# A change to a kernel

A Trainium2 kernel in Tile for eight cores. Each change is traced through the code before it is run; then its result is given, and at the end why.

## The inputs

From the reference program:

~~~python
D_MODEL = 1024
BATCH = 1
SEQ = 256
DEPTH = 2
CHUNK = 64
D_MIX = D_MODEL
POOL_WINDOWS = (2, 4, 8, 16)
N_POOL_GROUPS = len(POOL_WINDOWS)
D_POOL = D_MIX // 4
POOL_GC = D_POOL // N_POOL_GROUPS
D_SGU = D_MIX // 2
SGU_HEADS = 4
SGU_HD = D_SGU // SGU_HEADS
SGU_BLOCK = 128
D_CONV = D_MIX - D_POOL - D_SGU
CONV_W = 3
D_IN = D_POOL + 2 * D_SGU + 3 * D_CONV
SPLITS = (D_POOL, D_POOL + D_SGU, D_POOL + 2 * D_SGU, D_POOL + 2 * D_SGU + D_CONV, D_POOL + 2 * D_SGU + 2 * D_CONV)
D_FF = (7 * D_MODEL) // 2
N_EXPERTS = 8
TOP_K = 2
N_DENSE = (DEPTH + 1) // 2
N_MOE = DEPTH // 2
EPS = 1e-6
kernel_name = "hybrid_pool_sgu_shortconv_moe"
_drawn_inputs = setup_float32
def setup_float32(seed: int = 0) -> dict:
    key = jax.random.key(0)
    ks = jax.random.split(key, 24)
    def nrm(k, shape, scale):
        return jax.random.normal(k, shape, jnp.float32) * scale
    return {
        "x": nrm(ks[0], (BATCH, SEQ, D_MODEL), 1.0),
        "norm1_g": 1.0 + nrm(ks[1], (DEPTH, D_MODEL), 0.05),
        "w_in": nrm(ks[2], (DEPTH, D_MODEL, D_IN), D_MODEL ** -0.5),
        "pool_w": nrm(ks[3], (DEPTH, N_POOL_GROUPS, POOL_GC, POOL_GC), POOL_GC ** -0.5),
        "pool_scale": 1.0 + nrm(ks[4], (DEPTH, D_POOL), 0.1),
        "sgu_ln_g": 1.0 + nrm(ks[5], (DEPTH, D_SGU), 0.05),
        "sgu_ln_b": nrm(ks[6], (DEPTH, D_SGU), 0.02),
        "sgu_w": nrm(ks[7], (DEPTH, SGU_HEADS, SGU_BLOCK, SGU_BLOCK), SGU_BLOCK ** -0.5),
        "sgu_b": 1.0 + nrm(ks[8], (DEPTH, SGU_HEADS, SGU_BLOCK), 0.05),
        "conv_w": nrm(ks[9], (DEPTH, CONV_W, D_CONV), CONV_W ** -0.5),
        "group_g": 1.0 + nrm(ks[10], (DEPTH, D_MIX), 0.05),
        "w_out": nrm(ks[11], (DEPTH, D_MIX, D_MODEL), D_MIX ** -0.5),
        "norm2_g": 1.0 + nrm(ks[12], (DEPTH, D_MODEL), 0.05),
        "ffn_w_gate": nrm(ks[13], (N_DENSE, D_MODEL, D_FF), D_MODEL ** -0.5),
        "ffn_w_up": nrm(ks[14], (N_DENSE, D_MODEL, D_FF), D_MODEL ** -0.5),
        "ffn_w_down": nrm(ks[15], (N_DENSE, D_FF, D_MODEL), D_FF ** -0.5),
        "router_w": nrm(ks[16], (N_MOE, D_MODEL, N_EXPERTS), D_MODEL ** -0.5),
        "router_b": nrm(ks[17], (N_MOE, N_EXPERTS), 0.01),
        "moe_w_gate": nrm(ks[18], (N_MOE, N_EXPERTS, D_MODEL, D_FF), D_MODEL ** -0.5),
        "moe_w_up": nrm(ks[19], (N_MOE, N_EXPERTS, D_MODEL, D_FF), D_MODEL ** -0.5),
        "moe_w_down": nrm(ks[20], (N_MOE, N_EXPERTS, D_FF, D_MODEL), D_FF ** -0.5),
        "final_g": 1.0 + nrm(ks[21], (D_MODEL,), 0.05),
    }
def setup_float32(seed=0):
    import zlib
    import numpy as np
    out = dict(_drawn_inputs(seed))
    spreads = {}
    factors = {'sgu_ln_b': 3.386, 'router_b': 4.577}
    for name, (base, spread) in spreads.items():
        noise = np.random.default_rng([zlib.crc32(name.encode()), seed]).standard_normal(out[name].shape)
        drawn = base * np.exp(spread * noise) if base else spread * noise
        out[name] = __import__('jax').numpy.asarray(drawn.astype(out[name].dtype))
    for name, factor in factors.items():
        out[name] = (out[name] * factor).astype(out[name].dtype)
    return out
def setup_inputs():
    return {k: jnp.asarray(v).astype(jnp.bfloat16) for k, v in setup_float32(0).items()}
~~~

## The kernel

This version passes the check below. Parts that the changes do not touch are left out, as marked.

~~~python
import contextlib
import numpy as np
import ml_dtypes
import concourse.bass as bass
from concourse import mybir
G = [list(range(8))]
BF = mybir.dt.bfloat16
F32 = mybir.dt.float32
U32 = mybir.dt.uint32
AF = mybir.ActivationFunctionType
OP = mybir.AluOpType
EPS = 1e-6
CAP = 88
DEPTH = 3
DEEP = 6
FINE = 6
OVERFLOW = True
C8 = ("core_a", "core_b", "hbm")
C4 = ("core_a", "core_b")
def input_shard_spec():
    return {
        "pool_w": (None, C4, None, "hbm"),
        "pool_scale": (None, C8),
        "sgu_ln_g": (None, C8),
        "sgu_ln_b": (None, C8),
        "sgu_w": (None, C4, None, None),
        "sgu_b": (None, C4, None),
        "conv_w": (None, None, C8),
        "w_out": (None, None, C8),
        "norm2_g": (None, C8),
        "final_g": (C8,),
        "ffn_w_gate": (None, None, C8),
        "ffn_w_up": (None, None, C8),
        "ffn_w_down": (None, C8, None),
        "router_w": (None, C8, None),
        "moe_w_gate": (None, C8, None, None),
        "moe_w_up": (None, C8, None, None),
        "moe_w_down": (None, C8, None, None),
    }
def _tables():
    bf = ml_dtypes.bfloat16
    ident = np.eye(128, dtype=np.float32)
    ustrict = np.triu(np.ones((128, 128), np.float32), 1)
    ones = np.ones((128, 128), np.float32)
    ind3 = np.zeros((128, 4), np.float32)
    ind3[0:64, 0] = 1
# ... lines 47 to 56 left out
    iota = np.tile(np.arange(CAP, dtype=np.float32)[None], (128, 1))
    cb = np.concatenate([ident, ustrict, ones, ind3, ind24, ind8, iota], axis=1).astype(bf)
    band = np.zeros((8, 256, 256), np.float32)
    for c in range(8):
        w = 2 ** (c // 2 + 1)
        for i in range(256):
            lo = max(0, i - w + 1)
            band[c, lo:i + 1, i] = 1.0 / (i + 1 - lo)
            band[c, i, i] -= 1.0
# ... lines 66 to 69 left out
def kernel(tc, ins, outs):
# ... lines 71 to 76 left out
    NCH = 7
    FC = 512
    NCB = 644 + CAP
    NR = (256 + CAP - 1) // CAP - 1
    state = {"bulk": [], "depth": DEPTH}
    def bulk(o, s):
        d = nc.sync.dma_start(out=o, in_=s)
        if len(state["bulk"]) >= state["depth"]:
            tc.add_manual_dep(d.ins, state["bulk"][-state["depth"]].ins.name,
                              mybir.DependencyInfo(mybir.DependencyClass.Sync, mybir.DependencyReason.DATA),
                              reason="pace")
        state["bulk"].append(d)
    with contextlib.ExitStack() as es:
        P = es.enter_context(tc.sbuf_pool(name="persist", bufs=1))
        PS = es.enter_context(tc.psum_pool(name="pps", bufs=1))
        cnt = [0]
        def ps(shape, dt=F32, tag="ps"):
            cnt[0] += 1
            return PS.tile(shape, dt, name=f"ps{cnt[0]}", tag=tag, bufs=4)
        def pt_(shape, dt, name):
            return P.tile(shape, dt, name=name)
# ... lines 98 to 102 left out
        wd = [pt_([128, 4, 1024], BF, f"wd{i}") for i in range(6)]
        def load_chunk(i, gu=True, dn=True, fine=False):
            st = 1 if fine else 2
            for (t, src) in ((wg[i], "moe_w_gate"), (wu[i], "moe_w_up")) if gu else ():
                v = ins[src][0, 0].rearrange("(k p) f -> p k f", p=128)
                for k in range(0, 8, st):
                    bulk(t[:, k:k + st, :], v[:, k:k + st, i * FC:(i + 1) * FC])
            if not dn:
                return
            v = ins["moe_w_down"][0, 0].rearrange("(k p) f -> p k f", p=128)
            for k in range(4):
                for c in range(0, 1024, 512 * st):
                    bulk(wd[i][:, k, c:c + 512 * st], v[:, i * 4 + k, c:c + 512 * st])
        def carve(t, off, shape):
            n = int(np.prod(shape[1:]))
            v = t[:].rearrange("p a b -> p (a b)")[0:shape[0], off:off + n]
            if len(shape) == 3:
                v = v.rearrange("p (a b) -> p a b", a=shape[1])
            return v
        cb = pt_([128, 128], BF, "cb")
        cx = pt_([128, NCB - 128], BF, "cx")
        ident, ustrict, ones, ind3 = cb[:, 0:128], cx[:, 0:128], cx[:, 128:256], cx[:, 256:259]
        fi = pt_([128, 256 + CAP], F32, "fi")
        ind24, ind8, iota = fi[:, 0:128], fi[:, 128:256], fi[:, 256:256 + CAP]
        identf = pt_([128, 128], F32, "identf")
        bandt = pt_([128, 514], BF, "bandt")
        band = bandt[:, 0:512].rearrange("p (t i) -> p t i", t=2)
        pidt = pt_([128, 1], F32, "pidt")
        fgb = pt_([128, 128], BF, "fgb")
        rbb = pt_([128, 8], BF, "rbb")
        rw = pt_([128, 8], BF, "rw")
# ... lines 134 to 136 left out
        bufA = pt_([128, 8, 256], BF, "bufA")
        bufB = pt_([128, 8, 260], BF, "bufB")
        yrv = pt_([CAP, 8, 128], BF, "yrv")
        po = pt_([128, 8, 2, 128], BF, "po")
        lgr = pt_([128, 8, 2, 9], F32, "lgr")
        x3p = pt_([128, 256], F32, "x3p")
        R4 = "p r (t f) -> p r t f"
        yag = [bufA[:], bufA[:]]
        far = bufA[:]
        mo_recv = bufA[:].rearrange(R4, t=2)
        ob = bufA[:].rearrange("p r f -> p (r f)").rearrange("p (t d) -> p t d", t=2)
        xag = [bufB[:, :, 0:256], bufB[:, :, 0:256]]
        htok = bufB[:, :, 0:256].rearrange(R4, t=2)
        fin = bufB[:, :, 0:256].rearrange(R4, t=2)
        finss = bufB[:, :, 256:260].bitcast(F32)
        fs = po[:].rearrange("p r t f -> p r (t f)")
        pre = tc.sbuf_pool(name="pre", bufs=1)
        S = pre.__enter__()
        def sb(shape, dt, name, tag=None):
            return S.tile(shape, dt, name=name, tag=tag or name)
        W = [carve(wg[4], 0, [128, 8, 320]), carve(wd[4], 0, [128, 8, 320])]
# ... lines 158 to 165 left out
        def load_win(l):
            w = ins["w_in"][l].rearrange("(k p) c -> p k c", p=128)
            nc.sync.dma_start(out=W[l][:, :, 160:224], in_=w[:, :, bass.ds(pid * 64 + 768, 64)])
            nc.sync.dma_start(out=W[l][:, :, 224:288], in_=w[:, :, bass.ds((pid // 2) * 64, 64)])
            nc.sync.dma_start(out=W[l][:, :, 96:128], in_=w[:, :, bass.ds(pid * 32 + 1536, 32)])
            nc.sync.dma_start(out=W[l][:, :, 128:160], in_=w[:, :, bass.ds(pid * 32 + 1792, 32)])
            nc.sync.dma_start(out=W[l][:, :, 64:96], in_=w[:, :, bass.ds(pid * 32 + 1280, 32)])
            nc.sync.dma_start(out=W[l][:, :, 0:64], in_=w[:, :, bass.ds(pid * 64 + 256, 64)])
        def load_wo(l):
            w = ins["w_out"][l]
            nc.sync.dma_start(out=wo[l][0:64, :, :], in_=w[256:768, :].rearrange("(r p) c -> p r c", p=64))
            nc.sync.dma_start(out=wo[l][64:96, :, :], in_=w[0:256, :].rearrange("(r p) c -> p r c", p=32))
            nc.sync.dma_start(out=wo[l][96:128, :, :], in_=w[768:1024, :].rearrange("(r p) c -> p r c", p=32))
        sguw = sb([128, 2, 128], BF, "sguw")
        lnb = sb([128, 2, 64], BF, "lnb")
# ... lines 181 to 185 left out
        nc.scalar.dma_start(out=cb[:], in_=cb_d[:, 0:128])
        nc.sync.dma_start(out=xt[:, 0, :], in_=xv[:, 0, :])
        nc.scalar.dma_start(out=xt[:, 1, :], in_=xv[:, 1, :])
        load_win(0)
        nc.sync.dma_start(out=cx[:], in_=cb_d[:, 128:NCB])
        nc.sync.dma_start(out=bandt[:], in_=bp_d[bass.ds(pid, 1), :, :].rearrange("o p i -> p (o i)"))
        nc.gpsimd.dma_start(out=rows[13:15, 64:96], in_=ins["pool_scale"][:, :])
        nc.gpsimd.dma_start(out=rows[15:21, 64:96], in_=ins["conv_w"][:, :, :].rearrange("l w c -> (l w) c"))
# ... lines 194 to 199 left out
        gg_ = ins["group_g"]
        nc.sync.dma_start(out=rows[8:10, 0:64], in_=gg_[:, bass.ds(pid * 64 + 256, 64)])
        nc.sync.dma_start(out=rows[8:10, 64:128].rearrange("l (a c) -> l a c", a=2), in_=gg_[:, :].rearrange("l (a c) -> l a c", a=4)[:, 0:4:3, bass.ds(pid * 32, 32)])
        nc.sync.dma_start(out=rows[12:13, :], in_=ins["norm1_g"][1:2, bass.ds(pid * 128, 128)])
        load_wo(0)
        vg = ins["ffn_w_gate"][0].rearrange("(k p) f -> p k f", p=128)
# ... lines 206 to 214 left out
        load_wo(1)
        nc.gpsimd.dma_start(out=fgb[:], in_=ins["final_g"][:].partition_broadcast(128))
        nc.gpsimd.dma_start(out=rbb[:], in_=ins["router_b"][0].partition_broadcast(128))
        nc.gpsimd.dma_start(out=rw[:], in_=ins["router_w"][0])
        state["depth"] = FINE
        for i in range(4):
            load_chunk(i, fine=True)
        vst = [sb([128, 8, 2, 6], F32, f"vst{l}") for l in range(2)]
        yss = [sb([24, 256], F32, f"yss{l}") for l in range(2)]
        xss = [sb([8, 256], F32, f"xss{i}") for i in range(2)]
        nc.vector.memset(icol[:], 1.0 / 1024)
        nc.vector.memset(epst[:], EPS)
        es.callback(lambda: coll.__exit__(None, None, None))
        shared = [t[:] for t in vst + yss + xss + [bufA, bufB, yrv, lgr]]
        coll = tc.collective(replica_groups=G, shared_outs=shared, sems=16)
        cc = coll.__enter__()
        semi = iter(cc.sems)
        def bcast(dst, src, pat, kind="repeat"):
            s = next(semi)
            inc = cc.remote_dma_broadcast_einops(dst, src, remote_sem=s, **{kind: pat})
            cc.wait_inc(s, inc, acquire=[dst])
        def dep(a, b):
            tc.add_manual_dep(a.ins, b.ins.name, mybir.DependencyInfo(mybir.DependencyClass.NoSync, mybir.DependencyReason.SCHED_ONLY), reason="table order")
        def in_order(mark):
            last = {}
            for i in nc.cur_bb.bb.instructions[mark:]:
                if i.engine not in (mybir.EngineType.PE, mybir.EngineType.DVE, mybir.EngineType.Activation):
                    continue
                if i.engine in last:
                    tc.add_manual_dep(i, last[i.engine].name, mybir.DependencyInfo(mybir.DependencyClass.NoSync, mybir.DependencyReason.SCHED_ONLY), reason="program order")
                last[i.engine] = i
        tab = {"use": [], "ld": None}
        def A(*a, **k):
            i = nc.scalar.activation(*a, **k)
            if tab["ld"] is not None:
                dep(i, tab["ld"])
            tab["use"].append(i)
            return i
        def table(name):
            ld = nc.scalar.preload_act_table_set(name)
            for u in tab["use"]:
                dep(ld, u)
            tab["use"] = []
            tab["ld"] = ld
        RSQ = "abs_reciprocal_sqrt_and_small"
        SILU = "silu_and_others"
        table(RSQ)
        def rsqrt(dst, src):
            return A(dst, src, AF.Abs_reciprocal_sqrt, bias=epst[0:src.shape[0], 0:1])
        def scratch():
            cnt[0] += 1
            return ps([128, 256], tag="pd")
        kw = [None]
        def keepwarm(n, src, lhs=None):
            for _ in range(n):
                m = nc.tensor.matmul(kw[0][:, 0:src.shape[-1]], cb[0:src.shape[0], 0:128] if lhs is None else lhs, src, start=True, stop=True)
            return m
        wz = sb([128, 256], BF, "wz", tag="t3")
        nc.vector.memset(wz[:], 0.0)
        kw[0] = scratch()
        mark = len(nc.cur_bb.bb.instructions)
        keepwarm(12, wz[:], wz[:, 0:128])
        ss0 = sb([128, 2], F32, "ss0")
        r0 = sb([128, 2], F32, "r0")
        junk = po[:].rearrange("p r t f -> p (r t f)")[:, 0:1024]
        ptg = ps([128, 8], BF)
        nc.tensor.transpose(ptg[:], rowsg[:], ident[0:8, 0:8])
        cols1 = sb([128, 8], F32, "cols1")
        nc.vector.tensor_copy(cols1[:], ptg[:])
        cols = sb([128, 40], F32, "cols")
        gs = [cols[:, 10:11], cols[:, 11:12], cols[:, 12:13]]
        nc.gpsimd.tensor_copy(fi[:], cx[:, 260:260 + 256 + CAP])
        nc.gpsimd.tensor_copy(identf[:], ident)
        nc.gpsimd.tensor_copy(pidt[:], bandt[:, 512:513])
        dg = sb([128, 2, 128], F32, "dg", tag="t1")
# ... lines 290 to 296 left out
        def square(t):
            nc.scalar.activation(junk, xt[:, t, :], AF.Square, scale=1.0 / 32, accum_out=ss0[:, t:t + 1])
        def feed(k):
            pt = ps([128, 2, 128], BF)
            for t in range(2):
                nc.tensor.transpose(pt[:, t, :], xt[:, t, k * 128:(k + 1) * 128], ident)
            if k == 0:
                square(0)
            if k in (0, 2, 4, 5, 7):
                nc.vector.tensor_scalar(out=xT0[:, k, :], in0=pt[:].rearrange("p t f -> p (t f)"), scalar1=cols1[:, k:k + 1], scalar2=None, op0=OP.mult)
            else:
                nc.scalar.activation(xT0[:, k, :], pt[:].rearrange("p t f -> p (t f)"), AF.Copy, scale=cols1[:, k:k + 1])
            if k == 7:
                square(1)
                rsqrt(r0[:], ss0[:])
        def norm0():
            for t in range(2):
                nc.vector.tensor_scalar(out=dg[:, t, :], in0=ident, scalar1=r0[:, t:t + 1], scalar2=None, op0=OP.mult)
            nc.vector.tensor_tensor(out=ms0[:], in0=r0[:], in1=r0[:], op=OP.mult)
            return r0, ms0, rb0
        def between0():
            pb0 = ps([128, 256])
            for t in range(2):
                nc.tensor.matmul(pb0[:, t * 128:(t + 1) * 128], onesf[:], dg[:, t, :], start=True, stop=True)
            nc.vector.tensor_copy(rb0[:], pb0[:])
            ptr = ps([128, 40], BF)
            nc.tensor.transpose(ptr[:], rows[:], ident[0:40, 0:40])
            nc.vector.tensor_copy(cols[:], ptr[:])
            nc.gpsimd.tensor_tensor(out=dgw[64:96, :, :], in0=ident[64:96, 64:96].unsqueeze(1).broadcast_to([32, 6, 32]), in1=cols[64:96, 15:21].unsqueeze(2).broadcast_to([32, 6, 32]), op=OP.mult)
        WT = []
        def prep(l):
            pt = ps([128, 128], BF)
            nc.tensor.transpose(pt[:], sguw[:, l, :], ident)
            wt = sb([128, 128], BF, f"wt{l}")
            nc.vector.memset(wt[64:128, 0:64], 0.0)
            nc.scalar.copy(wt[0:64, :], pt[0:64, :])
            nc.scalar.copy(wt[64:128, 64:128], pt[64:128, 64:128])
            WT.append(wt)
# ... lines 335 to 337 left out
            def av(k):
                for t in range(2):
                    nc.tensor.matmul(pav[t], xT[:, k, t * 128:(t + 1) * 128], W[l][:, k, 160:288], start=(k == 0 and t == 0), stop=(k == 7 and t == 1))
# ... lines 341 to 363 left out
            def xc_():
                nc.vector.tensor_tensor(out=xc[96:128, :], in0=pT2[96:128, :], in1=rbc[96:128, :], op=OP.mult)
# ... lines 366 to 418 left out
            yT = sb([128, 256], BF, f"yT{l}", tag="yT")
# ... lines 420 to 439 left out
        def gather_x(i, xn, gcol):
# ... lines 441 to 453 left out
            def norm():
# ... lines 455 to 463 left out
                pb = ps([128, 256])
                pb_i = nc.tensor.matmul(pb[:], ind8[0:8, :], xss[i][:], start=True, stop=True)
                if i == 1:
                    dep(pb_i, pm_i)
                rb = sb([128, 256], F32, f"rb{i}", tag="rb")
                rsqrt(rb[:], pb[:])
                return rt, mt, rb
            return norm, xs
        x1 = mixer(0, xT0, norm0, xres, feed, between0)
        state["depth"] = DEEP
        load_chunk(4, dn=False)
        norm1, x1s = gather_x(0, x1, gs[0])
        act = sb([128, 4, 256], BF, "act")
        pdn = [ps([128, 2, 256], tag="pd") for m in range(4)]
        def ffn_down(f):
            n = 128 if f < 3 else 64
            for m in range(8):
                nc.tensor.matmul(pdn[m // 2][:, m % 2, :], fd[0:n, f, m * 128:(m + 1) * 128], act[0:n, f, :], start=(f == 0 and m % 2 == 0), stop=(f == 3 and m % 2 == 1))
        for f in range(4):
            n = 128 if f < 3 else 64
            pg = ps([128, 256])
            for k in range(8):
                lhs = ffw[:, k, f * 128:f * 128 + 128]
                nc.tensor.matmul(pg[:], lhs, xag[0][:, k, :], start=(k == 0), stop=(k == 7))
            if f == 0:
                _, _, rb1 = norm1()
                table(SILU)
            if f < 3:
                pu = ps([128, 256])
                for k in range(8):
                    nc.tensor.matmul(pu[:], ffw[:, k, 512 + f * 128:640 + f * 128], xag[0][:, k, :], start=(k == 0), stop=(k == 7))
                u_in, r_in = pu[:], rb1[:]
            else:
                u_in, r_in = pg[64:128, :], rb1[64:128, :]
            tg = sb([128, 256], F32, f"tg{f}", tag=f"t{1 + f % 2}")
# ... lines 499 to 506 left out
        for m in range(4):
            if m % 2 == 0:
                nc.vector.tensor_copy(fs[:, 2 * m:2 * m + 2, :], pdn[m][:])
            else:
                nc.scalar.copy(fs[:, 2 * m:2 * m + 2, :], pdn[m][:])
        bcast(far, fs, "R p S f -> S p R f", kind="rearrange")
        load_chunk(5)
        table(RSQ)
        kw[0] = scratch()
        keepwarm(8, fs[:, 7, :])
        prep(1)
        psum_r = ps([128, 256])
        nc.tensor.matmul(psum_r[:], identf[:], x1s[:], start=True, stop=False)
        for r in range(8):
            nc.tensor.matmul(psum_r[:], ident, far[:, r, :], start=False, stop=(r == 7))
        norm2, x2s = gather_x(1, psum_r, gs[2])
        x3 = mixer(1, xag[1], norm2, x2s)
        load_chunk(4, gu=False)
        xb = sb([128, 256], BF, "xb3", tag="xb")
        nc.vector.tensor_scalar(out=xb[:], in0=x3[:], scalar1=gs[1], scalar2=None, op0=OP.mult)
        sq = sb([128, 256], BF, "sq3", tag="sq")
        nc.scalar.activation(sq[:], x3[:], AF.Square)
        pl = ps([128, 2, 9])
        pt = ps([128, 2, 128], BF)
        for t in range(2):
            nc.tensor.matmul(pl[:, t, 0:8], xb[:, t * 128:(t + 1) * 128], rw[:], start=True, stop=True)
        for t in range(2):
            nc.tensor.matmul(pl[:, t, 8:9], sq[:, t * 128:(t + 1) * 128], icol[:], start=True, stop=True)
        for t in range(2):
            nc.tensor.transpose(pt[:, t, :], xb[:, t * 128:(t + 1) * 128], ident)
        ls = sb([128, 2, 9], F32, "ls")
        nc.vector.tensor_copy(ls[:], pl[:])
        bcast(lgr[:], ls[:], "R p t f -> S p R t f")
        hs = sb([128, 2, 128], BF, "hs")
        nc.scalar.copy(hs[:], pt[:])
        bcast(htok, hs[:], "R p t f -> S p R t f")
        nc.scalar.copy(x3p[:], x3[:])
        kw[0] = scratch()
        keepwarm(16, xb[:])
        in_order(mark)
        def pf(shape, name, dt=F32):
            return pt_(shape, dt, name)
        lsum = pf([128, 2, 9], "lsum")
        nc.vector.tensor_reduce(out=lsum[:], in_=lgr[:].rearrange("p r t f -> p t f r"), axis=mybir.AxisListType.X, op=OP.add)
        rt = pf([128, 2], "rt")
        rsqrt(rt[:], lsum[:, :, 8])
        table(SILU)
        lg = pf([128, 2, 8], "lg")
        m8 = pf([128, 2, 8], "m8")
        mi = pf([128, 2, 8], "mi", U32)
        for t in range(2):
            nc.vector.scalar_tensor_tensor(out=lg[:, t, :], in0=lsum[:, t, 0:8], scalar=rt[:, t:t + 1], in1=rbb[:], op0=OP.mult, op1=OP.add)
            nc.vector.max(out=m8[:, t, :], in_=lg[:, t, :])
            nc.vector.max_index(out=mi[:, t, :], in_max=m8[:, t, :], in_values=lg[:, t, :])
        sel = pf([128, 2, 2], "sel")
        nc.vector.tensor_scalar(out=sel[:], in0=mi[:, :, 0:2], scalar1=pidt[:], scalar2=None, op0=OP.is_equal)
        mkb = pf([128, 2], "mkb", BF)
        nc.vector.tensor_tensor(out=mkb[:], in0=sel[:, :, 0], in1=sel[:, :, 1], op=OP.add)
        ppos = ps([128, 3])
        nc.tensor.matmul(ppos[:, 0:1], ustrict, mkb[:, 0:1], start=True, stop=True)
        nc.tensor.matmul(ppos[:, 1:2], ones, mkb[:, 0:1], start=True, stop=False)
        nc.tensor.matmul(ppos[:, 1:2], ustrict, mkb[:, 1:2], start=False, stop=True)
        nc.tensor.matmul(ppos[:, 2:3], ones, mkb[:, 0:1], start=True, stop=False)
        nc.tensor.matmul(ppos[:, 2:3], ones, mkb[:, 1:2], start=False, stop=True)
        mr = pf([128, 2], "mr")
        nc.vector.tensor_tensor(out=mr[:], in0=mkb[:], in1=rt[:], op=OP.mult)
        pos = pf([128, 3], "pos")
        pos_i = nc.vector.tensor_copy(pos[:], ppos[:])
        gate = pf([128, 2, 2], "gate")
        wt_ = pf([128, 2], "wt_")
        cnti = pf([128, 1], "cnti", mybir.dt.int32)
        dep(nc.vector.tensor_copy(cnti[:], pos[:, 2:3]), pos_i)
        def gates(after):
            for j in range(2):
                dep(nc.vector.tensor_tensor(out=gate[:, :, j], in0=m8[:, :, j], in1=m8[:, :, 1 - j], op=OP.subtract), after)
            A(gate[:], gate[:], AF.Tanh, scale=0.5)
            nc.vector.tensor_scalar(out=gate[:], in0=gate[:], scalar1=0.5, scalar2=0.5, op0=OP.mult, op1=OP.add)
            wown = pf([128, 2, 2], "wown")
            nc.vector.tensor_tensor(out=wown[:], in0=gate[:], in1=sel[:], op=OP.mult)
            nc.vector.tensor_tensor(out=wt_[:], in0=wown[:, :, 0], in1=wown[:, :, 1], op=OP.add)
        def all_experts():
            mif = pf([128, 2, 2], "mif")
            nc.vector.tensor_copy(mif[:], mi[:, :, 0:2])
            oh = pf([128, 2, 2, 8], "oh")
            ohw = pf([128, 2, 2, 8], "ohw")
            for j in range(2):
                for t in range(2):
                    nc.vector.tensor_scalar(out=oh[:, j, t, :], in0=iota[:, 0:8], scalar1=mif[:, t, j:j + 1], scalar2=None, op0=OP.is_equal)
                    nc.vector.tensor_scalar(out=ohw[:, j, t, :], in0=oh[:, j, t, :], scalar1=gate[:, t, j:j + 1], scalar2=None, op0=OP.mult)
            mk8 = pf([128, 2, 8], "mk8", BF)
            nc.vector.tensor_tensor(out=mk8[:], in0=oh[:, 0], in1=oh[:, 1], op=OP.add)
            nc.vector.tensor_tensor(out=wt8[:], in0=ohw[:, 0], in1=ohw[:, 1], op=OP.add)
            return mk8
        def positions(mk8):
            pp8 = ps([128, 2, 8])
            nc.tensor.matmul(pp8[:, 0, :], ustrict, mk8[:, 0, :], start=True, stop=True)
            nc.tensor.matmul(pp8[:, 1, :], ones, mk8[:, 0, :], start=True, stop=False)
            nc.tensor.matmul(pp8[:, 1, :], ustrict, mk8[:, 1, :], start=False, stop=True)
            nc.vector.tensor_copy(pos8[:], pp8[:])
        pos8 = pf([128, 2, 8], "pos8")
        wt8 = pf([128, 2, 8], "wt8")
        nc.gpsimd.memset(po[:], 0.0)
        pre.__exit__(None, None, None)
        L = es.enter_context(tc.sbuf_pool(name="late", bufs=1, reuse_waits="tile"))
        wg.append(L.tile([128, 8, FC], BF, name="wg6"))
        wu.append(L.tile([128, 8, FC], BF, name="wu6"))
        wd.append(L.tile([128, 4, 1024], BF, name="wd6"))
        load_chunk(6)
        M = L
        last_sg = [None]
        sw8T = M.tile([CAP, 8, 2, 128], BF, name="sw8T")
        def select(tag, after=None):
            ssel = M.tile([128, 2, CAP], BF, name="ssel" + tag, tag="ssel", bufs=1)
            for t in range(2):
                ss_i = nc.vector.tensor_scalar(out=ssel[:, t, :], in0=iota, scalar1=pos[:, t:t + 1], scalar2=mr[:, t:t + 1], op0=OP.is_equal, op1=OP.mult)
            hsel = M.tile([128, 8, CAP], BF, name="hsel" + tag, bufs=1)
            for q in range(2):
                pgt = ps([128, 4, CAP])
                for kk in range(4):
                    for t in range(2):
                        nc.tensor.matmul(pgt[:, kk, :], htok[:, q * 4 + kk, t, :], ssel[:, t, :], start=(t == 0), stop=(t == 1))
                if q == 0:
                    nc.vector.tensor_copy(hsel[:, 0:4, :], pgt[:])
                else:
                    nc.scalar.copy(hsel[:, 4:8, :], pgt[:])
            if after is not None:
                after(ss_i)
            return hsel
        def hidden(i, hsel):
            pg = ps([128, 4, CAP])
            pu = ps([128, 4, CAP])
            for f in range(4):
                for k in range(8):
                    nc.tensor.matmul(pg[:, f, :], wg[i][:, k, f * 128:(f + 1) * 128], hsel[:, k, :], start=(k == 0), stop=(k == 7))
            for f in range(4):
                for k in range(8):
                    nc.tensor.matmul(pu[:, f, :], wu[i][:, k, f * 128:(f + 1) * 128], hsel[:, k, :], start=(k == 0), stop=(k == 7))
            sg = M.tile([128, 4, CAP], BF, name="sg", bufs=2)
            last_sg[0] = A(sg[:], pg[:], AF.Silu)
            a = M.tile([128, 4, CAP], BF, name="a", bufs=2)
            for hh in range(2):
                nc.vector.tensor_tensor(out=a[:, hh * 2:hh * 2 + 2, :], in0=sg[:, hh * 2:hh * 2 + 2, :], in1=pu[:, hh * 2:hh * 2 + 2, :], op=OP.mult)
            return a
        def down(i, a, py, first, last):
            for f in range(4):
                for m in range(8):
                    nc.tensor.matmul(py[m // 4][:, m % 4, :], wd[i][:, f, m * 128:(m + 1) * 128], a[:, f, :],
                                     start=(first and f == 0 and m % 4 == 0), stop=(last and f == 3 and m % 4 == 3))
        def y_copy(tag, py):
            yT_ = M.tile([128, 8, CAP], BF, name="yT" + tag, bufs=1)
            nc.vector.tensor_copy(yT_[:, 0:4, :], py[0][:])
            nc.scalar.copy(yT_[:, 4:8, :], py[1][:])
            return yT_
        def swt_of(e):
            swt = M.tile([128, 2, CAP], BF, name="swt", bufs=2)
            for t in range(2):
                nc.vector.tensor_scalar(out=swt[:, t, :], in0=iota, scalar1=pos8[:, t, e:e + 1], scalar2=wt8[:, t, e:e + 1], op0=OP.is_equal, op1=OP.mult)
            return swt
        def combine_weights(e, swt):
            pst = ps([CAP, 2, 128], BF)
            for t in range(2):
                nc.tensor.transpose(pst[:, t, :], swt[:, t, :], ident)
            nc.scalar.copy(sw8T[:, e], pst[:])
        hsel = select("", gates)
        def overflow_round():
            nc.vector.tensor_scalar(out=pos[:, 0:2], in0=pos[:, 0:2], scalar1=-float(CAP), scalar2=None, op0=OP.add)
            hso = select("o")
            swt = M.tile([128, 2, CAP], BF, name="swto", tag="swt", bufs=2)
            for t in range(2):
                nc.vector.tensor_scalar(out=swt[:, t, :], in0=iota, scalar1=pos[:, t:t + 1], scalar2=wt_[:, t:t + 1], op0=OP.is_equal, op1=OP.mult)
            pst = ps([CAP, 2, 128], BF)
            for t in range(2):
                nc.tensor.transpose(pst[:, t, :], swt[:, t, :], ident)
            swT = M.tile([CAP, 2, 128], BF, name="swT", bufs=1)
            nc.vector.tensor_copy(swT[:], pst[:])
            pyo = [ps([128, 4, CAP], tag="pd") for h in range(2)]
            for i in range(NCH):
                down(i, hidden(i, hso), pyo, i == 0, i == NCH - 1)
            yTo = y_copy("o", pyo)
            ybo = M.tile([CAP, 1024], BF, name="ybo", tag="yb", bufs=1)
            for h in range(2):
                pyt = ps([CAP, 512], BF)
                for m in range(4):
                    nc.tensor.transpose(pyt[:, m * 128:(m + 1) * 128], yTo[:, h * 4 + m, :], ident)
                nc.scalar.copy(ybo[:, h * 512:(h + 1) * 512], pyt[:])
            for h in range(2):
                for t in range(2):
                    pc = ps([128, 4, 128])
                    nc.tensor.matmul(pc[:].rearrange("p a b -> p (a b)"), swT[:, t, :], ybo[:, h * 512:(h + 1) * 512], start=True, stop=True)
                    dst = po[:, h * 4:(h + 1) * 4, t, :]
                    nc.vector.tensor_tensor(out=dst, in0=dst, in1=pc[:], op=OP.add)
        count = nc.values_load(cnti[0:1, 0:1], min_val=0, max_val=256)
        mark = len(nc.cur_bb.bb.instructions)
        py = None
        acts = {}
        for i in range(NCH - 1):
            if i == 0:
                mk8 = all_experts()
            sw = [swt_of(e) for e in (2 * i - 2, 2 * i - 1)] if 1 <= i <= 4 else []
            acts[i] = hidden(i, hsel)
            if i == 0:
                positions(mk8)
                py = [ps([128, 4, CAP], tag="pd") for h in range(2)]
            else:
                down(i - 1, acts[i - 1], py, i == 1, False)
            for j, w in enumerate(sw):
                combine_weights(2 * i - 2 + j, w)
        down(NCH - 2, acts[NCH - 2], py, False, True)
        yT_ = y_copy("", py)
        L6 = NCH - 1
        a6 = hidden(L6, hsel)
        py2 = [ps([CAP, 512], tag="pd") for h in range(2)]
        for h in range(2):
            for m in range(4):
                nc.tensor.matmul(py2[h][:, m * 128:(m + 1) * 128], yT_[:, h * 4 + m, :], ident, start=(m == 0), stop=False)
        for f in range(4):
            for h in range(2):
                nc.tensor.matmul(py2[h][:], a6[:, f, :], wd[L6][:, f, h * 512:(h + 1) * 512], start=False, stop=(f == 3))
        yb = M.tile([CAP, 1024], BF, name="yb", bufs=1)
        nc.vector.tensor_copy(yb[:, 0:512], py2[0][:])
        nc.scalar.copy(yb[:, 512:1024], py2[1][:])
        in_order(mark)
        if OVERFLOW:
            kf = ps([128, 256 + CAP])
            for _ in range(5):
                nc.tensor.matmul(kf[:], identf[:], fi[:], start=True, stop=True)
            with tc.If(count > CAP):
                with tc.For_i(0, NR):
                    overflow_round()
        mark = len(nc.cur_bb.bb.instructions)
        bcast(yrv[:], yb[:].rearrange("p (S f) -> p S f", S=8), "R p S f -> S p R f", kind="rearrange")
        bcast(mo_recv, po[:], "R p S t f -> S p R t f", kind="rearrange")
        tab["use"], tab["ld"] = [], None
        table(RSQ)
        px4 = [ps([128, 128]) for t in range(2)]
        for t in range(2):
            nc.tensor.matmul(px4[t][:], x3p[:, t * 128:(t + 1) * 128], identf[:], start=True, stop=False)
        for t in range(2):
            for e in range(8):
                nc.tensor.matmul(px4[t][:], sw8T[:, e, t, :], yrv[:, e, :], start=False, stop=False)
        for t in range(2):
            for r in range(8):
                nc.tensor.matmul(px4[t][:], ident, mo_recv[:, r, t, :], start=False, stop=(r == 7))
        x4g = M.tile([128, 260], BF, name="x4g")
        j4 = M.tile([128, 2, 128], F32, name="j4")
        for t in range(2):
            nc.vector.tensor_tensor(out=x4g[:, t * 128:(t + 1) * 128], in0=px4[t][:], in1=fgb[:], op=OP.mult)
            nc.scalar.activation(j4[:, t, :], px4[t][:], AF.Square, scale=1.0 / 32, accum_out=x4g[:, 256 + 2 * t:258 + 2 * t].bitcast(F32))
        bcast(bufB[:].bitcast(U32), x4g[:].bitcast(U32), "R p f -> S p R f")
        fs_ = M.tile([128, 2], F32, name="fs_")
        nc.vector.tensor_reduce(out=fs_[:], in_=finss.rearrange("p r t -> p t r"), axis=mybir.AxisListType.X, op=OP.add)
        rsqrt(fs_[:], fs_[:])
        in_order(mark)
        obv = [ob[:, t, :].rearrange("p (r f) -> p r f", r=8) for t in range(2)]
        nc.vector.tensor_scalar(out=obv[0], in0=fin[:, :, 0, :], scalar1=fs_[:, 0:1], scalar2=None, op0=OP.mult)
        nc.scalar.activation(obv[1][:, 0:5, :], fin[:, 0:5, 1, :], AF.Copy, scale=fs_[:, 1:2])
        nc.vector.tensor_scalar(out=obv[1][:, 5:8, :], in0=fin[:, 5:8, 1, :], scalar1=fs_[:, 1:2], scalar2=None, op0=OP.mult)
        for t in range(2):
            (nc.sync if t == 0 else nc.scalar).dma_start(out=out[0, t * 128:(t + 1) * 128, :], in_=ob[:, t, :])
~~~

## The check

Each version is built for the chip and then run in the instruction-level simulator with its race detector on. The run must end, and the outputs must be finite and agree with the reference within bounds. A version can fail by a data race, a semaphore race, a deadlock, NaN or inf, wrong values, a read of memory that it has not written, or a refusal by the build. The simulator fills memory that was never written with NaN and refuses most reads of bytes that still belong to an earlier tile. Tile gives a tile its slot at its first write; tiles of one tag take their slots in the order in which the code first writes them, while other ready work may be reordered; a deadlock over slots is found when the kernel is built. The race detector takes semaphore waits and drains, with what follows from them, as order. Queue order serves between TensorE's matmuls and transposes, except in the row-tile case below; on another engine it does not order a compute instruction's write after an earlier compute instruction's read, whatever the distance. It also counts as data races, when nothing orders them, two engines on one PSUM bank and 32-partition quadrant, reads included; two matmuls from different row tiles of one tiling mode into one bank and quadrant; and two Pool instructions in which different Q7 cores both read or both write the same 16 partitions, the cores being counted from each operand's start partition. A wait on an engine's compute instruction covers its earlier compute instructions. Most reads of SBUF or PSUM bytes last written under another tensor's name are refused, padding included.

## Change 1, to the kernel above

~~~diff
--- before.py
+++ after.py
@@ -14,7 +14,6 @@
 DEPTH = 3
 DEEP = 6
 FINE = 6
-OVERFLOW = True
 C8 = ("core_a", "core_b", "hbm")
 C4 = ("core_a", "core_b")
 def input_shard_spec():
@@ -229,8 +228,8 @@
         coll = tc.collective(replica_groups=G, shared_outs=shared, sems=16)
         cc = coll.__enter__()
         semi = iter(cc.sems)
-        def bcast(dst, src, pat, kind="repeat"):
-            s = next(semi)
+        def bcast(dst, src, pat, kind="repeat", sem=None):
+            s = sem if sem is not None else next(semi)
             inc = cc.remote_dma_broadcast_einops(dst, src, remote_sem=s, **{kind: pat})
             cc.wait_inc(s, inc, acquire=[dst])
         def dep(a, b):
@@ -562,20 +561,17 @@
         nc.vector.tensor_scalar(out=sel[:], in0=mi[:, :, 0:2], scalar1=pidt[:], scalar2=None, op0=OP.is_equal)
         mkb = pf([128, 2], "mkb", BF)
         nc.vector.tensor_tensor(out=mkb[:], in0=sel[:, :, 0], in1=sel[:, :, 1], op=OP.add)
-        ppos = ps([128, 3])
+        ppos = ps([128, 2])
         nc.tensor.matmul(ppos[:, 0:1], ustrict, mkb[:, 0:1], start=True, stop=True)
         nc.tensor.matmul(ppos[:, 1:2], ones, mkb[:, 0:1], start=True, stop=False)
         nc.tensor.matmul(ppos[:, 1:2], ustrict, mkb[:, 1:2], start=False, stop=True)
-        nc.tensor.matmul(ppos[:, 2:3], ones, mkb[:, 0:1], start=True, stop=False)
-        nc.tensor.matmul(ppos[:, 2:3], ones, mkb[:, 1:2], start=False, stop=True)
         mr = pf([128, 2], "mr")
         nc.vector.tensor_tensor(out=mr[:], in0=mkb[:], in1=rt[:], op=OP.mult)
-        pos = pf([128, 3], "pos")
+        pos = pf([128, 2], "pos")
         pos_i = nc.vector.tensor_copy(pos[:], ppos[:])
         gate = pf([128, 2, 2], "gate")
         wt_ = pf([128, 2], "wt_")
         cnti = pf([128, 1], "cnti", mybir.dt.int32)
-        dep(nc.vector.tensor_copy(cnti[:], pos[:, 2:3]), pos_i)
         def gates(after):
             for j in range(2):
                 dep(nc.vector.tensor_tensor(out=gate[:, :, j], in0=m8[:, :, j], in1=m8[:, :, 1 - j], op=OP.subtract), after)
@@ -598,11 +594,16 @@
             nc.vector.tensor_tensor(out=wt8[:], in0=ohw[:, 0], in1=ohw[:, 1], op=OP.add)
             return mk8
         def positions(mk8):
-            pp8 = ps([128, 2, 8])
+            pp8 = ps([128, 3, 8])
             nc.tensor.matmul(pp8[:, 0, :], ustrict, mk8[:, 0, :], start=True, stop=True)
             nc.tensor.matmul(pp8[:, 1, :], ones, mk8[:, 0, :], start=True, stop=False)
             nc.tensor.matmul(pp8[:, 1, :], ustrict, mk8[:, 1, :], start=False, stop=True)
-            nc.vector.tensor_copy(pos8[:], pp8[:])
+            for t in range(2):
+                nc.tensor.matmul(pp8[:, 2, :], ones, mk8[:, t, :], start=(t == 0), stop=(t == 1))
+            nc.vector.tensor_copy(pos8[:], pp8[:, 0:2, :])
+            mx = pf([128, 1], "mx")
+            nc.vector.tensor_reduce(out=mx[:], in_=pp8[:, 2, :], axis=mybir.AxisListType.X, op=OP.max)
+            nc.vector.tensor_copy(cnti[:], mx[:])
         pos8 = pf([128, 2, 8], "pos8")
         wt8 = pf([128, 2, 8], "wt8")
         nc.gpsimd.memset(po[:], 0.0)
@@ -695,7 +696,6 @@
                     nc.tensor.matmul(pc[:].rearrange("p a b -> p (a b)"), swT[:, t, :], ybo[:, h * 512:(h + 1) * 512], start=True, stop=True)
                     dst = po[:, h * 4:(h + 1) * 4, t, :]
                     nc.vector.tensor_tensor(out=dst, in0=dst, in1=pc[:], op=OP.add)
-        count = nc.values_load(cnti[0:1, 0:1], min_val=0, max_val=256)
         mark = len(nc.cur_bb.bb.instructions)
         py = None
         acts = {}
@@ -706,6 +706,7 @@
             acts[i] = hidden(i, hsel)
             if i == 0:
                 positions(mk8)
+                count = nc.values_load(cnti[0:1, 0:1], min_val=0, max_val=256)
                 py = [ps([128, 4, CAP], tag="pd") for h in range(2)]
             else:
                 down(i - 1, acts[i - 1], py, i == 1, False)
@@ -726,40 +727,45 @@
         nc.vector.tensor_copy(yb[:, 0:512], py2[0][:])
         nc.scalar.copy(yb[:, 512:1024], py2[1][:])
         in_order(mark)
-        if OVERFLOW:
-            kf = ps([128, 256 + CAP])
-            for _ in range(5):
-                nc.tensor.matmul(kf[:], identf[:], fi[:], start=True, stop=True)
-            with tc.If(count > CAP):
-                with tc.For_i(0, NR):
-                    overflow_round()
-        mark = len(nc.cur_bb.bb.instructions)
-        bcast(yrv[:], yb[:].rearrange("p (S f) -> p S f", S=8), "R p S f -> S p R f", kind="rearrange")
-        bcast(mo_recv, po[:], "R p S t f -> S p R t f", kind="rearrange")
-        tab["use"], tab["ld"] = [], None
-        table(RSQ)
-        px4 = [ps([128, 128]) for t in range(2)]
-        for t in range(2):
-            nc.tensor.matmul(px4[t][:], x3p[:, t * 128:(t + 1) * 128], identf[:], start=True, stop=False)
-        for t in range(2):
-            for e in range(8):
-                nc.tensor.matmul(px4[t][:], sw8T[:, e, t, :], yrv[:, e, :], start=False, stop=False)
-        for t in range(2):
-            for r in range(8):
-                nc.tensor.matmul(px4[t][:], ident, mo_recv[:, r, t, :], start=False, stop=(r == 7))
-        x4g = M.tile([128, 260], BF, name="x4g")
-        j4 = M.tile([128, 2, 128], F32, name="j4")
-        for t in range(2):
-            nc.vector.tensor_tensor(out=x4g[:, t * 128:(t + 1) * 128], in0=px4[t][:], in1=fgb[:], op=OP.mult)
-            nc.scalar.activation(j4[:, t, :], px4[t][:], AF.Square, scale=1.0 / 32, accum_out=x4g[:, 256 + 2 * t:258 + 2 * t].bitcast(F32))
-        bcast(bufB[:].bitcast(U32), x4g[:].bitcast(U32), "R p f -> S p R f")
-        fs_ = M.tile([128, 2], F32, name="fs_")
-        nc.vector.tensor_reduce(out=fs_[:], in_=finss.rearrange("p r t -> p t r"), axis=mybir.AxisListType.X, op=OP.add)
-        rsqrt(fs_[:], fs_[:])
-        in_order(mark)
-        obv = [ob[:, t, :].rearrange("p (r f) -> p r f", r=8) for t in range(2)]
-        nc.vector.tensor_scalar(out=obv[0], in0=fin[:, :, 0, :], scalar1=fs_[:, 0:1], scalar2=None, op0=OP.mult)
-        nc.scalar.activation(obv[1][:, 0:5, :], fin[:, 0:5, 1, :], AF.Copy, scale=fs_[:, 1:2])
-        nc.vector.tensor_scalar(out=obv[1][:, 5:8, :], in0=fin[:, 5:8, 1, :], scalar1=fs_[:, 1:2], scalar2=None, op0=OP.mult)
-        for t in range(2):
-            (nc.sync if t == 0 else nc.scalar).dma_start(out=out[0, t * 128:(t + 1) * 128, :], in_=ob[:, t, :])
+        tsem = [next(semi) for _ in range(3)]
+        def tail(dense):
+            mark = len(nc.cur_bb.bb.instructions)
+            tab["use"], tab["ld"] = [], None
+            bcast(yrv[:], yb[:].rearrange("p (S f) -> p S f", S=8), "R p S f -> S p R f", kind="rearrange", sem=tsem[0])
+            if dense:
+                bcast(mo_recv, po[:], "R p S t f -> S p R t f", kind="rearrange", sem=tsem[1])
+            table(RSQ)
+            px4 = [ps([128, 128]) for t in range(2)]
+            for t in range(2):
+                nc.tensor.matmul(px4[t][:], x3p[:, t * 128:(t + 1) * 128], identf[:], start=True, stop=False)
+            for t in range(2):
+                for r in range(8 if dense else 0):
+                    nc.tensor.matmul(px4[t][:], ident, mo_recv[:, r, t, :], start=False, stop=False)
+                for e in range(8):
+                    nc.tensor.matmul(px4[t][:], sw8T[:, e, t, :], yrv[:, e, :], start=False, stop=(e == 7))
+            x4g = M.tile([128, 260], BF, name="x4g", tag="x4g", bufs=1)
+            j4 = M.tile([128, 2, 128], F32, name="j4", tag="j4", bufs=1)
+            ss4 = M.tile([128, 2], F32, name="ss4", tag="ss4", bufs=1)
+            for t in range(2):
+                nc.vector.tensor_tensor(out=x4g[:, t * 128:(t + 1) * 128], in0=px4[t][:], in1=fgb[:], op=OP.mult)
+            for t in range(2):
+                nc.scalar.activation(j4[:, t, :], px4[t][:], AF.Square, scale=1.0 / 32, accum_out=ss4[:, t:t + 1])
+            nc.vector.tensor_copy(x4g[:, 256:260].bitcast(F32), ss4[:])
+            bcast(bufB[:].bitcast(U32), x4g[:].bitcast(U32), "R p f -> S p R f", sem=tsem[2])
+            fs_ = M.tile([128, 2], F32, name="fs_", tag="fs_", bufs=1)
+            nc.vector.tensor_reduce(out=fs_[:], in_=finss.rearrange("p r t -> p t r"), axis=mybir.AxisListType.X, op=OP.add)
+            rsqrt(fs_[:], fs_[:])
+            in_order(mark)
+            obv = [ob[:, t, :].rearrange("p (r f) -> p r f", r=8) for t in range(2)]
+            nc.vector.tensor_scalar(out=obv[0], in0=fin[:, :, 0, :], scalar1=fs_[:, 0:1], scalar2=None, op0=OP.mult)
+            nc.scalar.activation(obv[1][:, 0:5, :], fin[:, 0:5, 1, :], AF.Copy, scale=fs_[:, 1:2])
+            nc.vector.tensor_scalar(out=obv[1][:, 5:8, :], in0=fin[:, 5:8, 1, :], scalar1=fs_[:, 1:2], scalar2=None, op0=OP.mult)
+            for t in range(2):
+                (nc.sync if t == 0 else nc.scalar).dma_start(out=out[0, t * 128:(t + 1) * 128, :], in_=ob[:, t, :])
+        with tc.If(count < CAP + 1) as fits:
+            tail(False)
+        with fits.Else():
+            tab["use"], tab["ld"] = [], None
+            with tc.For_i(0, NR):
+                overflow_round()
+            tail(True)
~~~

### Trace

1. The diff, in order.
 - `OVERFLOW` goes; its only use was the removed `if OVERFLOW`.
 - `bcast` gains `sem=None`, so a caller may name the semaphore.
 - `ppos` and `pos` shrink from 3 to 2 columns; two matmuls and the old `cnti` copy go.
 - `pp8` grows to [128,3,8]; row 2 holds totals. A new persist tile `mx` [128,1] feeds `cnti`.
 - `values_load` moves into trip i=0, after `positions(mk8)`.
 - The `kf` matmuls go.
 - `tsem` takes three semaphores. `tail(dense)` wraps the ending in an `If` (without `mo_recv`) and in an `Else` (rounds, then the dense tail).
 - Within the tail, the `mo_recv` matmuls precede the `yrv` ones, `ss4` takes the square sums and a Vector copy puts them into `x4g`; `x4g`, `j4`, `ss4` and `fs_` get tags with bufs=1.
 - Left out: `_tables`, `gather_x`, `mixer` and `norm` in part. None of them is changed.

2. Does anything still read `pos[:, 2:3]`? `select` reads `pos[:, t:t + 1]` with t=0,1. The round updates `pos[:, 0:2]`. The only reader of column 2 was the removed copy. `pos_i` is now unused, and the `dep` that named it went with it.

3. `pp8` is 3·8·4 = 96 bytes, inside one 2 KiB bank.
 - Row 0: one matmul, start=True.
 - Row 1: `ones` with start=True clears the bank's bits but not row 0's data, then `ustrict` with start=False adds where its own bits are set.
 - Row 2: t=0 start=True, t=1 start=False. The second finds columns 16 to 23 set and adds.
 The groups follow one another and are never open together. The Trainium skill's PSUM page says `first_mm` clears bits and leaves data, so rows 0 and 1 survive.

4. Is the new `cnti` legal, and written before it is read? `tensor_reduce` with max reads eight fp32 PSUM values on Vector, one tensor input, and writes `mx` in SBUF. `tensor_copy(cnti[:], mx[:])` converts an integer no larger than 256 to int32 exactly. Both are recorded dependencies, and Tile puts a semaphore on the same-engine read after write. `values_load` reads `cnti[0:1, 0:1]`, so that copy is its producer. `mx` comes from the persist pool after "late" is open, as do `mif`, `oh`, `ohw` and `mk8`; it adds one small padded slot.

5. Can the moved `values_load` close a cycle with `in_order(mark)`? It now lies between the mark and the call, so its loads on PE, Vector and Scalar may enter the chains. Trip 0 runs `all_experts` (Vector), `hidden(0)` (PE, Scalar, Vector), the `positions` matmuls (PE), then copy, reduce and `cnti` copy (Vector), then the load. Each engine's load waits on a Vector instruction that precedes it, whose inputs are PE matmuls written still earlier. Every edge points backward. The following `down(0, …)` on PE only waits longer. No cycle forms.

6. The branch now contains communication. Could eight cores choose differently? Formerly `count` was one core's own total. Now `mk8` comes from `oh[:, 0] + oh[:, 1]`, which compares `mi` with `iota[:, 0:8]` for all experts, not with `pidt`. `mi` comes from `lsum`, a reduction over `lgr`, which every core receives whole with sender r in slot r; `rbb` is `router_b` on every core. The arithmetic and order are the same, so the maximum agrees and all cores take one branch. The divergence hang closes on the `oh` line.

7. Is the `fits` result right without `po`? `count < CAP + 1` means every expert has at most 88 tokens, with positions 0 to 87, all covered by `iota`. `po` would be zero from `nc.gpsimd.memset(po[:], 0.0)`. Eight zero contributions are dropped, so the sum is unchanged. For a larger count, NR = (256+87)//88 − 1 = 2 rounds cover positions 88 to 263, and the dense tail adds `mo_recv`.

8. Semaphores. Three are drawn once, before the branches, for `yrv`, `mo_recv` and `bufB`. The old tail drew three as well, so the iterator is drained no further. `tsem[0]` and `tsem[2]` now have two broadcast-and-wait pairs each and `tsem[1]` one, but the branches exclude each other, so on any path at most one set of arrivals on each meets one wait. `tsem[1]` is idle when the counts fit. Could the `Else` wait expect the `If` arrivals too? `wait_inc(s, inc)` is given the amount of its own broadcast, and no printed line adds the other one. How the builder counts an `inc` across branches is not shown; this remains a risk.

9. Cross-core hazards after dropping `mo_recv`. The send into `bufB` overwrites a peer's `htok`. Its source needs `px4`, which needs all of `yrv`; each peer sends `yb` only after `hidden`, whose `hsel` consumed all eight `htok` blocks. In the `Else`, the rounds read `htok` before the tail starts, and the loop's edge is a full barrier. So the `yrv` arrival still carries the order. `ob` lies on `bufA`; on the fitting path nothing remote writes `bufA` after the earlier broadcasts, whose local readers Tile tracks.

10. Accumulation in `px4`: `x3p` with start=True goes to two separate tiles, then t=0 does 8 or 0 dense matmuls and 8 `yrv` ones, ending at `e == 7`; t=1 the same. One start per bank, and nothing clears the other tile. Vector and Scalar both read each bank; Tile serializes pairs on one bank, so no conflict arises.

11. `ss4`: two Scalar accumulators write columns 0 and 1, and Vector copies both into `x4g[:, 256:260].bitcast(F32)`, byte offset 512, two fp32 values. The 256 product columns plus these fill all 260 before the uint32 send. `finss` reads exactly those positions of `bufB`. No byte is unwritten.

12. Activation tables. `tail` resets `tab` and loads RSQ within its branch; `rsqrt` takes a `dep` on the load. In the `Else` the rounds' Silu runs with the SILU table loaded before the branch, since the `If` body was not run; the RSQ load follows the loop. `Square` carries no table dep itself, but `in_order` places it after the load, as in the old tail.

13. Slots: the second `x4g`, `j4`, `ss4` and `fs_` reuse tags whose first tiles end in the `If` body. All readers of the first lie in that body, so no release waits on later code. The two `px4` tiles need 2 of the 4 "ps" slots; nothing older is still held there. `mark` is taken inside each branch, and after the loop in the `Else`, so the same-block slice is sound. `Else` directly follows its `If`. Growth is `ss4`, 8 bytes padded.

14. Weighing: no certain fault was met. The riskiest new access is the remote send and wait inside a branch, closed by the all-expert count of `oh`, which makes every core agree, and by at most one use of each `tsem` per path. What remains is the builder's bookkeeping of collectives in two branches; it would most likely appear as a hang. The forecast is a pass.

Verdict before the run: it passes the check (chance of passing: 71 in 100).

### Result

The version deadlocked.

~~~text
concourse.bass_interp.DeadlockException: Deadlock detected!
Tile ybo_2674 (needed by I-1903, BassTileLoopBlock from kernel.py::769) is waiting for a slot of tag 'yb' of pool 'late' (bufs=1); all of that tag's slots are held by yb_1858.
If the tiles on a line above must be live at the same time, raise bufs= for their tag or give some of them another tag.
Core 0 deadlocked waiting for tile slot ybo_2674 (space=SB, bytes=262144, tag=Some("yb_late_1002")) in instruction I-1903
Core 0, ins I-2701, InstRemoteDMABroadcastHostgenTriggerAnt from kernel.py::233 deadlocked waiting for instruction I-2692, InstTensorTensor from kernel.py::698 to complete in instruction I-2701
Core 0, ins I-2701, InstRemoteDMABroadcastHostgenTriggerAnt from kernel.py::233 deadlocked waiting for instruction I-2689, InstTensorTensor from kernel.py::698 to complete in instruction I-2701
Core 0, ins I-2702, InstRemoteWaitInc from kernel.py::234 deadlocked waiting for instruction I-2701, InstRemoteDMABroadcastHostgenTriggerAnt from kernel.py::233 to complete in instruction I-2702
Core 0, ins I-2706, InstMatmult from kernel.py::740 deadlocked waiting for instruction I-2697, InstMatmult from kernel.py::696 to start in instruction I-2706
Core 0, ins I-2707, InstMatmult from kernel.py::740 deadlocked waiting for instruction I-2706, InstMatmult from kernel.py::740 to start in instruction I-2707
Core 0, ins I-2708, InstMatmult from kernel.py::743 deadlocked waiting for instruction I-2701, InstRemoteDMABroadcastHostgenTriggerAnt from kernel.py::233 to complete in instruction I-2708
Core 0, ins I-2708, InstMatmult from kernel.py::743 
~~~

## Trying a fix

The first line names the fault: I-1903, the round loop in `Else`, needs `ybo_2674`, but `yb_1858` holds the only slot of tag 'yb'. `yb` is written before the branch and read by `bcast(yrv[:], yb[:]...` in both arms, so it stays live past that loop. Formerly this send stood outside the `If` and could be scheduled ahead of it; `tail` moved it inside. The lines for I-2701 to I-2708 follow from the unrun loop; the last is cut. `ybo` needs its own slot: 262144 bytes, 2048 per partition. SBUF is nearly full by count, so `hselo` takes `hsel`'s slot and `yTo` takes `yT`'s, each 1408 bytes; their first tiles are last read before the branch. The other shared tags, `ssel`, `swt`, `sg` and `a`, hold nothing the tail reads.

~~~diff
--- before.py
+++ after.py
@@ -621,5 +621,5 @@
             for t in range(2):
                 ss_i = nc.vector.tensor_scalar(out=ssel[:, t, :], in0=iota, scalar1=pos[:, t:t + 1], scalar2=mr[:, t:t + 1], op0=OP.is_equal, op1=OP.mult)
-            hsel = M.tile([128, 8, CAP], BF, name="hsel" + tag, bufs=1)
+            hsel = M.tile([128, 8, CAP], BF, name="hsel" + tag, tag="hsel", bufs=1)
             for q in range(2):
                 pgt = ps([128, 4, CAP])
@@ -655,5 +655,5 @@
                                      start=(first and f == 0 and m % 4 == 0), stop=(last and f == 3 and m % 4 == 3))
         def y_copy(tag, py):
-            yT_ = M.tile([128, 8, CAP], BF, name="yT" + tag, bufs=1)
+            yT_ = M.tile([128, 8, CAP], BF, name="yT" + tag, tag="yT", bufs=1)
             nc.vector.tensor_copy(yT_[:, 0:4, :], py[0][:])
             nc.scalar.copy(yT_[:, 4:8, :], py[1][:])
@@ -685,5 +685,5 @@
                 down(i, hidden(i, hso), pyo, i == 0, i == NCH - 1)
             yTo = y_copy("o", pyo)
-            ybo = M.tile([CAP, 1024], BF, name="ybo", tag="yb", bufs=1)
+            ybo = M.tile([CAP, 1024], BF, name="ybo", tag="ybo", bufs=1)
             for h in range(2):
                 pyt = ps([CAP, 512], BF)
~~~

The loop's `ybo` no longer waits for `yb`. If names served as default tags, space changes by 2048 - 2·1408 = -768 bytes per partition. `hsel` ends with `hidden(L6, hsel)` and `yT` with the matmuls into `py2`, both before the branch, so the new sharing resembles that of `ssel` and `swt`. The remaining risk is a second fault in the collectives or tables of the two arms, which the build had not reached. Chance of passing: 76 in 100.

The patched version passed the check.

The run confirms that separating `ybo` from `yb` breaks the cycle and that the two new sharings build. No run tested those sharings alone, so the need for them is unproven; "SBUF is nearly full by count" partly guesses at left-out allocations. The patch cures the fault and keeps the whole change, giving up only the separate slots of `hselo` and `yTo`. The patched version was not run on a chip.

## Why change 1 failed

The deciding rule is Tile's release: a tile gives up its slot only after all its accessors, and one accessor of `yb` lies in the `Else` that contains the loop. In the passing kernel the same shared tag stood, but the `yb` broadcast needed nothing from the rounds, so the scheduler could likely issue it before the `If` and free the slot. An `If` is scheduled as a discrete unit, so that escape is gone. The printed lines, which are cut, do not list the `yrv` send of the `Else` among the instructions held up; so the slot was likely to be released only at a point after the loop, but the exact release point is not printed.

On a chip. The build stops while the instructions are being ordered, so no program exists and nothing reaches a chip.

The trace in hindsight. Step 13 went wrong. It checked "`x4g`, `j4`, `ss4` and `fs_`" and the "ps" slots, but not the tags already in use. It never listed the tiles that `overflow_round` allocates against those the moved tail reads. The printed `tag="yb", bufs=1` beside the tail's read of `yb` would have shown the fault.

Step 9 is false for the `Else`. It says the rounds read `htok` before the tail starts and that the `yrv` arrival carries the order. The `yrv` broadcast needs only `yb`, and a loop's barrier joins one core's engines, not eight cores. There the `mo_recv` arrivals carry the order, since each peer sends `po` after its rounds and `px4` needs all of them.

Step 8's open risk is settled: a dependent inside an arm waits for that arm's own count. Step 14 expected any hang from the collectives' bookkeeping; the message lists a remote broadcast and its wait only as held up behind the rounds, and the patched version passed with that bookkeeping unchanged.

To carry over. When a tile's last read moves into an `If` or `Else` arm, list every tile first written in either arm, loops included, that shares its tag, and check that with the given `bufs` none needs the slot before the outer tile can be released.
